# A change to a kernel

A Trainium2 kernel in Tile for eight cores. Each change is traced through the code before it is run; then its result is given, and at the end why.

## The inputs

From the reference program:

~~~python
D_MODEL = 2048
BATCH = 1
SEQ = 256
DEPTH = 2
CHUNK = 64
Q_BLOCK = 128
N_A = DEPTH // 2
N_B = DEPTH - N_A
RWKV_HEAD = 64
RWKV_HEADS = D_MODEL // RWKV_HEAD
DECAY_LORA = max(32, int(round(1.8 * D_MODEL ** 0.5 / 32)) * 32)
AAA_LORA = max(32, int(round(1.8 * D_MODEL ** 0.5 / 32)) * 32)
GN_EPS = 64e-5
DIFF_HEADS = D_MODEL // 256
DIFF_HEAD_DIM = D_MODEL // DIFF_HEADS // 2
SUBLN_EPS = 1e-5
DEEPNORM_ALPHA = (2.0 * DEPTH) ** 0.25
DEEPNORM_BETA = (8.0 * DEPTH) ** -0.25
LN_EPS = 1e-5
DEPTH_2 = 1
N_META = 16
POOL_WIDTH = D_MODEL // 2
POOL_WINDOWS = (2, 4, 8, 16)
N_POOL_GROUPS = len(POOL_WINDOWS)
POOL_GROUP_DIM = POOL_WIDTH // N_POOL_GROUPS
CONV_WIDTH = D_MODEL // 2
CONV_KERNEL = 31
D_FF = 4 * D_MODEL
IN_COLS = POOL_WIDTH + 2 * CONV_WIDTH + 2 * D_MODEL
RMS_EPS = 1e-6
_drawn_inputs = setup_float32
def setup_float32(seed=0):
    out = dict(first_inputs(seed))
    for name, value in second_inputs(seed + 1).items():
        if name != "x":
            out[name + "_2"] = value
    return out
def setup_float32(seed=0):
    import zlib
    import numpy as np
    out = dict(_drawn_inputs(seed))
    spreads = {}
    factors = {'a_mu_lora': 5.28,
     'a_w1': 8.0,
     'a_w2': 8.0,
     'a_k_k': 7.893,
     'a_k_a': 5.662,
     'a_gn_g': 5.921,
     'a_gn_b': 22.965,
     'b_lambda': 8.0,
     'b_subln_g': 7.82,
     'ln_b': 3.906,
     'b_dw_2': 3.358,
     'conv_ln_b_2': 6.52}
    for name, (base, spread) in spreads.items():
        noise = np.random.default_rng([zlib.crc32(name.encode()), seed]).standard_normal(out[name].shape)
        drawn = base * np.exp(spread * noise) if base else spread * noise
        out[name] = __import__('jax').numpy.asarray(drawn.astype(out[name].dtype))
    for name, factor in factors.items():
        out[name] = (out[name] * factor).astype(out[name].dtype)
    return out
def setup_inputs():
    return {k: jnp.asarray(v).astype(jnp.bfloat16) for k, v in setup_float32(0).items()}
~~~

## The kernel

This version passes the check below. Parts that the changes do not touch are left out, as marked.

~~~python
import math
import ml_dtypes
import numpy as np
import concourse.bass as bass
from concourse import mybir
A = mybir.ActivationFunctionType
O = mybir.AluOpType
X = mybir.AxisListType.X
BF = mybir.dt.bfloat16
F32 = mybir.dt.float32
R8 = ("core_a", "core_b", "hbm")
G8 = [list(range(8))]
ALPHA = 4.0 ** 0.25
LAM0 = 0.8 - 0.6 * math.exp(-0.3)
KC = 38.8
EM = math.exp(-0.5)
def input_shard_spec():
    last = (None, None, R8)
    return {
        "a_w_in": (None, None, None, R8),
        "a_w0": (None, R8), "a_w2": last, "a_a0": (None, R8), "a_a2": last,
        "a_k_k": (None, R8), "a_k_a": (None, R8), "a_r_k": (None, R8, None),
        "a_gn_g": (None, R8), "a_gn_b": (None, R8), "a_w_out": (None, R8, None),
        "w_k_shared": (None, R8), "w_v_shared": (None, R8),
        "b_w_out": (None, R8, None), "w_pool_out_2": last, "w_dw_2": last, "b_dw_2": (None, R8),
        "w_conv_out_2": last, "conv_ln_g_2": (None, R8), "conv_ln_b_2": (None, R8), "w_o_2": (None, R8, None), "w_up_2": last,
        "w_down_2": (None, R8, None),
    }
# ... lines 29 to 65 left out
def kernel(tc, ins, outs):
    nc = tc.nc
    V, S, P, T, D = nc.vector, nc.scalar, nc.gpsimd, nc.tensor, nc.sync
# ... lines 69 to 72 left out
    HX = (0, 1)
    with tc.sbuf_pool(name="wp", bufs=1) as wp, tc.sbuf_pool(name="kp", bufs=1) as kp, \
# ... lines 75 to 78 left out
        NB = {}
        def ps(shape, dt=F32):
            return pp.tile(shape, dt, name="ps", tag="ps")
        NB = dict(xs=2, Mo0=2, Mo1=2, Mo2=2, RB=2, KA=2, RK=2, gat=2, sb=2, f=2, sga=2, dc=2, oy=2, m_=2, zf=2, aT=2,
                  xg=2, e_=2, gs2=2, os=2)
        def tmp(shape, dt=BF, tag=None, bufs=None):
            return cur["tp"].tile(shape, dt, name=tag, tag=tag, bufs=bufs or NB.get(tag, 1))
        def mm(out, l, r, a=True, z=True):
            return T.matmul(out, lhsT=l, rhs=r, start=a, stop=z)
        def pin(inst):
            tc.keep_in_program_order(inst)
        def fill(n, src):
            p_ = ps([128, src.shape[1]])
            for _ in range(n):
                pin(mm(p_[:], src[:, 0:128], src))
        def tt(e, out, a, b, op):
            return e.tensor_tensor(out=out, in0=a, in1=b, op=op)
        def ts(e, out, a, s1, op0, s2=None, op1=None):
            if op1 is None:
                e.tensor_scalar(out=out, in0=a, scalar1=s1, scalar2=None, op0=op0)
            else:
                e.tensor_scalar(out=out, in0=a, scalar1=s1, scalar2=s2, op0=op0, op1=op1)
        def act(out, in_, f, **k):
            return S.activation(out=out, in_=in_, func=f, **k)
        def kpv(ap):
            return ap.rearrange("(k p) c -> p k c", p=128)
        def pkv(ap):
            return ap.rearrange("(p k) c -> p k c", p=128)
        def wload(t, src, n, dim=1):
            st = t.shape[1] // n
            for i in range(n):
                D.dma_start(out=t[:, i * st:(i + 1) * st, :], in_=src[:, i * st:(i + 1) * st, :])
        for t in ("sgd", "sgc", "aa", "cs", "pex", "piv", "kk"):
            tmp([128, 2, 256], F32, t)
        xt = wp.tile([128, 2, 2048], BF, name="xt", tag="xt")
# ... lines 114 to 116 left out
        mk = kp.tile([128, 14, 128], BF, name="mk")
        md = masks_d[:, :].rearrange("p (m c) -> p m c", c=128)
        P.dma_start(out=mk[:, 0, :], in_=md[:, 0, :])
        (I_, MD, MO16, MO32, MO64, MDT, MS, MI, MIN, BLK, O2048, O1024, O256, HM) = [mk[:, i, :] for i in range(14)]
        MOFF = [MO16, MO32, MO64]
        mub = kp.tile([128, 6, 16], BF, name="mub")
        P.dma_start(out=mub[:, 4:6, :], in_=ins["a_mu_lora"][0].rearrange("s (p k) -> p s k", k=16))
        P.dma_start(out=mub[:, 0:4, :], in_=ins["a_mu_proj"][0].rearrange("s (p k) -> p s k", k=16))
        rows = kp.tile([128, 2, 128], BF, name="rows")
        V.memset(rows[:], 0.0)
        fill(14, rows[:].rearrange("p a c -> p (a c)"))
        rowe = kp.tile([16, 128], BF, name="rowe")
# ... lines 129 to 137 left out
        lora = wp.tile([128, 4, 16, 96], BF, name="lora", tag="lora")
# ... lines 139 to 141 left out
        xwb = wp.tile([128, 16384], BF, name="xw", tag="w32b")
# ... lines 143 to 145 left out
        xsb = wp.tile([128, 4, 16, 256], BF, name="xsb", tag="big")
# ... lines 147 to 151 left out
        w2 = wp.tile([96, 256], BF, name="w2")
        a2 = wp.tile([96, 256], BF, name="a2")
        w32a = wp.tile([128, 4, 16, 256], BF, name="w32a", tag="w32a")
        wload(w32a[:, 1], pkv(ins["a_w_in"][0][1]), 2)
        D.dma_start(out=w2[:], in_=ins["a_w2"][0])
        D.dma_start(out=a2[:], in_=ins["a_a2"][0])
        wload(w32a[:, 0], pkv(ins["a_w_in"][0][0]), 2)
        D.dma_start(out=mk[:, 1:, :], in_=md[:, 1:, :])
        for i in (2, 3):
            wload(w32a[:, i], pkv(ins["a_w_in"][0][i]), 2)
        gnb = tmp([128, 2, 256], BF, "gnb")
        D.dma_start(out=gnb[:, 0, :], in_=ins["a_gn_g"][:, :].to_broadcast([128, 256]))
        D.dma_start(out=gnb[:, 1, :], in_=ins["a_gn_b"][:, :].to_broadcast([128, 256]))
        bdr = kp.tile([1, 128], BF, name="bdr")
        D.dma_start(out=bdr[:], in_=ins["b_dw_2"][:, :])
        wo1 = wp.tile([128, 2, 2048], BF, name="wo1", tag="wo")
        wload(wo1, kpv(ins["a_w_out"][0]), 2)
        core = kp.tile([128, 640], F32, name="core")
        D.dma_start(out=core[:], in_=core_d[bass.ds(pid_s, 1), :, :].rearrange("o p c -> p (o c)"))
        full = {}
        fr = [0, 0]
        for k, sl, src, n in (("ln_g0", 0, ins["ln_g"][0], 16), ("ln_b0", 0, ins["ln_b"][0], 16),
                              ("ln_g1", 0, ins["ln_g"][1], 16), ("ln_b1", 0, ins["ln_b"][1], 16),
                              ("g_pre", 0, ins["g_pre_mix_2"][0], 16), ("g_post", 0, ins["g_post_mix_2"][0], 16),
                              ("g_pml", 0, ins["g_pre_mlp_2"][0], 16), ("g_pom", 0, ins["g_post_mlp_2"][0], 16),
                              ("dw", 1, ins["w_dw_2"][0].flatten(), 31), ("subln", 1, ins["b_subln_g"][0], 2), ("pscale", 1, ins["pool_scale_2"][0], 8),
                              ("lam", 1, ins["b_lambda"][0].flatten(), 4)):
            D.dma_start(out=rows[fr[sl]:fr[sl] + n, sl, :], in_=src.rearrange("(r c) -> r c", c=128))
            full[k] = (sl, fr[sl], n)
            fr[sl] += n
        wo2 = wp.tile([128, 2, 2048], BF, name="wo2", tag="lora")
        wload(wo2, kpv(ins["b_w_out"][0]), 2)
        wgp = wp.tile([128, 2, 8, 256], BF, name="wgp", tag="xt")
        wgr, wpo = wgp[:, 0], wgp[:, 1]
        D.dma_start(out=wgr, in_=ins["w_pool_grp_2"][0].rearrange("g c d -> (g c) d").rearrange("(k p) d -> p k d", p=128))
        D.dma_start(out=wpo, in_=kpv(ins["w_pool_out_2"][0]))
        cst = kp.tile([128, 6], F32, name="cst")
        for i, v in enumerate((1e-5, 64e-5, 1e-6, KC, -KC, 12.0 * math.log(2.0))):
            V.memset(cst[:, i:i + 1], v)
        EPS5, GNE, EPS6, CKC, CNKC, CLN = [cst[:, i:i + 1] for i in range(6)]
        ones32 = kp.tile([128, 128], F32, name="ones32")
        V.memset(ones32[:], 1.0)
        o2k32 = kp.tile([128, 128], F32, name="o2k32")
        V.memset(o2k32[:], 1.0 / 2048)
        muf = kp.tile([128, 6, 16], F32, name="muf")
        V.tensor_copy(muf[:], mub[:])
        for h in HX:
            for b in range(2):
                pt = ps([128, 8, 128], BF)
                for i in range(8):
                    k = b * 8 + i
                    T.transpose(pt[:, i, :], xt[:, h, k::16], I_)
                o = xT[:, b * 8:b * 8 + 8, 2 + 128 * h:130 + 128 * h]
                if b:
                    act(o, pt[:], A.Copy)
                else:
                    V.tensor_copy(o, pt[:])
        def own_c(k, j):
            return vE[:, own[k] + j:own[k] + j + 1]
        def sig(out, in_ap, shape, bias=None, tag="sgc"):
            c = tmp(shape, F32, tag)
            if bias is None:
                ts(V, c[:], in_ap, -40.0, O.max)
            else:
                for j in range(2):
                    ts(V, c[:, j], in_ap[j], bias[j], O.add, -40.0, O.max)
            act(c[:], c[:], A.Exp, scale=-1.0)
            act(c[:], c[:], A.Ln, bias=1.0)
            act(out, c[:], A.Exp, scale=-1.0)
        for i, w in enumerate((w1, a1)):
            tt(P, w1m[:, i], w, mub[:, 4 + i, :].unsqueeze(2).to_broadcast([128, 16, 96]), O.mult)
        x_ = xT[:, :, 2:258]
        for h in HX:
            hs = slice(128 * h, 128 * h + 128)
            tt(V, xx[:, :, hs], xT[:, :, 1 + 128 * h:129 + 128 * h], x_[:, :, hs], O.subtract)
        vE = kp.tile([128, 16], F32, name="vE")
        pt = ps([128, 16], BF)
        T.transpose(pt[:], rowe[:], mk[0:16, 0, 0:16])
        V.tensor_copy(vE[:], pt[:])
        um0 = kp.tile([128, 16, 16], BF, name="um0")
        def meta_prep():
            tt(V, mss[:, 0:1], mss[:, 0:1], mss[:, 1:2], O.add)
            act(mss[:, 0:1], mss[:, 0:1], A.Ln, scale=1.0 / 2048, bias=EPS6[0:16])
            act(mss[:, 0:1], mss[:, 0:1], A.Exp, scale=-0.5)
            ts(V, mt, mt, mss[:, 0:1], O.mult)
            pt = ps([128, 16, 16], BF)
            for k in range(16):
                i_ = T.transpose(pt[:, k, :], mt[:, k * 128:(k + 1) * 128], mk[0:16, 0, 0:16])
                if k == 0:
                    pin(i_)
            act(um0[:], pt[:], A.Copy)
        xs = {}
        def mix(i):
            m_ = xsb[:, i]
            for k in range(16):
                if i == 1 or i == 0 and k % 4:
                    ts(V, m_[:, k, :], xx[:, k, :], muf[:, i, k:k + 1], O.mult)
                else:
                    act(m_[:, k, :], xx[:, k, :], A.Copy, scale=muf[:, i, k:k + 1])
            for b in range(2):
                sl = slice(8 * b, 8 * b + 8)
                tt(P if i == 2 else V, m_[:, sl, :], m_[:, sl, :], x_[:, sl, :], O.add)
            return m_
        pl = [ps([96, 256]) for _ in range(2)]
        for i, w in enumerate((w1, a1)):
            for k in range(16):
                mm(pl[i][:], w[:, k, :], x_[:, k, :], k == 0, False)
            for k in range(16):
                mm(pl[i][:], w1m[:, i, k, :], xx[:, k, :], False, k == 15)
        xs[1] = mix(1)
        th = tmp([96, 256], F32, "ysq", 2)
        ts(V, th[:], pl[0][:], -20.0, O.max)
        act(th[:], th[:], A.Exp, scale=-2.0)
        act(th[:], th[:], A.Ln, bias=1.0)
        act(th[:], th[:], A.Exp, scale=-1.0)
        mss = tmp([16, 2], F32, "mss")
        junk = tmp([16, 1024], BF, "RB")
        for i in range(2):
            pin(act(junk[:], mt[:, i * 1024:(i + 1) * 1024], A.Square, accum_out=mss[:, i:i + 1]))
        thb = tmp([96, 2, 256], BF, "kr")
        ts(V, thb[:, 0, :], th[:], 2.0, O.mult, -1.0, O.add)
        V.tensor_copy(thb[:, 1, :], pl[1][:])
        pz = [[ps([128, 256]) for j in range(2)] for _ in range(2)]
        def lora2():
            for i, w in enumerate((w2, a2)):
                for j in range(2):
                    mm(pz[i][j][:], w[:, j * 128:(j + 1) * 128], thb[:, i, :])
        def projT(i, m_):
            pj = [ps([128, 256]) for j in range(2)]
            for j in range(2):
                if j and i == 1:
                    lora2()
                for k in range(16):
                    mm(pj[j][:], w32a[:, i, k, j * 128:(j + 1) * 128], m_[:, k, :], k == 0, k == 15)
            return pj
        pj = projT(1, xs[1])
        sg = tmp([128, 2, 256], F32, "sgd")
        sig(sg[:], [p[:] for p in pz[0]], [128, 2, 256], [own_c("a_w0", j) for j in range(2)])
        aa = tmp([128, 2, 256], F32, "aa")
        sig(aa[:], [p[:] for p in pz[1]], [128, 2, 256], [own_c("a_a0", j) for j in range(2)])
        cs = tmp([128, 2, 256], F32, "cs")
        for j in range(2):
            for h in HX:
                hs = slice(128 * h, 128 * h + 128)
                V.tensor_tensor_scan(out=cs[:, j, hs], data0=ones32[:], data1=sg[:, j, hs], initial=0.0, op0=O.mult, op1=O.add)
        tt(V, sg[:], cs[:], sg[:], O.subtract)
        pe = tmp([128, 2], F32, "pe")
        act(pe[:], cs[:, :, 127], A.Exp, scale=-EM)
        pex = tmp([128, 2, 256], F32, "pex")
        act(pex[:], sg[:], A.Exp, scale=-EM, bias=CKC)
        piv = tmp([128, 2, 256], F32, "piv")
        act(piv[:], cs[:], A.Exp, scale=EM, bias=CNKC)
        act(cs[:], cs[:], A.Exp, scale=-EM, bias=CKC)
        rkb = tmp([128, 2, 4], BF, "rkb")
        for j in range(2):
            ts(V, rkb[:, j, :], HM[:, 4 * j:4 * j + 4], own_c("a_r_k", j), O.mult)
        omka = tmp([128, 2], F32, "omka")
        ts(V, omka[:], vE[:, own["a_k_a"]:own["a_k_a"] + 2], -1.0, O.mult, 1.0, O.add)
        PL = tmp([128, 2, 128], F32, "PL")
        for j in range(2):
            ts(V, PL[:, j], BLK, pe[:, j:j + 1], O.mult)
        xs[0] = mix(0)
        kk = tmp([128, 2, 256], F32, "kk")
        kr = tmp([128, 2, 256], BF, "kr")
        for j in range(2):
            ts(V, kk[:, j], pj[j][:], own_c("a_k_k", j), O.mult)
            act(kr[:, j], pj[j][:], A.Copy)
        ksq = tmp([128, 2, 256], BF, "ksq")
        act(ksq[:], kk[:], A.Square)
        pjr = projT(0, xs[0])
        pn = ps([128, 2, 256])
        for j in range(2):
            mm(pn[:, j, :], BLK, ksq[:, j, :])
        rn = tmp([128, 2, 256], F32, "sgc")
        ts(V, rn[:], pn[:], 1e-24, O.max)
        act(rn[:], rn[:], A.Ln, scale=float(2 ** 24))
        act(rn[:], rn[:], A.Exp, scale=-0.5, bias=CLN)
        tt(V, kk[:], kk[:], rn[:], O.mult)
        xs[2] = mix(2)
        k2 = tmp([128, 2, 256], F32, "k2")
        for j in range(2):
            ts(P, k2[:, j], aa[:, j], own_c("a_k_a", j), O.mult, omka[:, j:j + 1], O.add)
        tt(P, k2[:], k2[:], kr[:], O.mult)
        AR = tmp([128, 2, 2, 256], BF, "AR")
        BT = tmp([128, 2, 256], BF, "BT")
        KT = tmp([128, 2, 256], BF, "KT")
        tt(V, AR[:, :, 0, :], kk[:], pex[:], O.mult)
        tt(V, kk[:], kk[:], aa[:], O.mult)
        tt(V, BT[:], kk[:], piv[:], O.mult)
        tt(P, KT[:], k2[:], piv[:], O.mult)
        wgm = xsb[:, 3]
        for b in range(2):
            sl = slice(8 * b, 8 * b + 8)
            pin(tt(P, wgm[:, sl, :], w32a[:, 3, sl, :], mub[:, 3, sl].unsqueeze(2).to_broadcast([128, 8, 256]), O.mult))
        rk = tmp([128, 2, 256], BF, "ksq")
        for j in range(2):
            tt(V, AR[:, j, 1, :], pjr[j][:], cs[:, j], O.mult)
            pin(tt(V, rk[:, j], k2[:, j], pjr[j][:], O.mult))
        Vt = tmp([128, 2, 4, 64], BF, "Vt")
        B1 = tmp([128, 2, 4, 64], F32, "B1")
        G1 = tmp([128, 2, 4, 64], F32, "G1")
        St = tmp([128, 2, 2, 64], BF, "St")
        yTs = kp.tile([128, 2, 2, 128], BF, name="yTs")
        def vproj():
            for h in HX:
                hs = slice(128 * h, 128 * h + 128)
                pj = ps([128, 256])
                for k in range(16):
                    mm(pj[:], xs[2][:, k, hs], w32a[:, 2, k, :], k == 0, k == 15)
                act(Vt[:, h].rearrange("p a b -> p (a b)"), pj[:], A.Copy)
        def bonus():
            bon = tmp([128, 2, 4], F32, "bon")
            for h in HX:
                hs = slice(128 * h, 128 * h + 128)
                pb = ps([128, 4])
                for j in range(2):
                    mm(pb[:], rk[:, j, hs], rkb[:, j, :], j == 0, j == 1)
                V.tensor_copy(bon[:, h], pb[:])
                tt(P, B1[:, h], Vt[:, h], bon[:, h].unsqueeze(2).to_broadcast([128, 4, 64]), O.mult)
                b1f = B1[:, h].rearrange("p a b -> p (a b)")
                tt(P, b1f, b1f, gnb[:, 1, :], O.add)
        def gproj():
            pg = []
            for h in HX:
                pj = ps([128, 256])
                pg.append(pj)
                for k in range(16):
                    mm(pj[:], x_[:, k, 128 * h:128 * h + 128], w32a[:, 3, k, :], k == 0, False)
            yield
            for h in HX:
                hs = slice(128 * h, 128 * h + 128)
                pj = pg[h]
                for k in range(16):
                    i_ = mm(pj[:], xx[:, k, hs], wgm[:, k, :], False, k == 15)
                    if k % 4 == 0:
                        pin(i_)
                    if k % 4 == 3 and k < 15:
                        yield
                gs = tmp([128, 256], F32, "ysq", 2)
                sig(gs[:], pj[:], [128, 256], tag="sgg")
                tt(V, gs[:], gs[:], pj[:], O.mult)
                b1f = B1[:, h].rearrange("p a b -> p (a b)")
                tt(P, b1f, b1f, gs[:], O.mult)
                tt(P, G1[:, h].rearrange("p a b -> p (a b)"), gs[:], gnb[:, 0, :], O.mult)
        def b4(m, n=2):
            return m.unsqueeze(1).to_broadcast([128, n, 128])
        vproj()
        gp = gproj()
        next(gp)
        pair = {}
        scr = [w32a[:, i].rearrange("p (t n) (m c) -> p t (n m) c", t=8, c=128) for i in HX]
        for k in ("Dm", "DT", "AB", "D2", "D2T", "D4", "D4T", "D8"):
            i = len(pair)
            pair[k] = scr[1][:, 2 * i:2 * i + 2] if i < 4 else scr[0][:, 2 * i - 8:2 * i - 6]
        for k, t in (("A1", "sgd"), ("A2", "sgc"), ("A4", "aa"), ("XT0", "cs"), ("X0", "pex"), ("XT1", "piv"), ("X1", "kk"),
                     ("XT2", "k2"), ("RB", "RB"), ("KA", "KA"), ("RK", "RK"), ("XT3", "XT3"), ("X2", "X2")):
            pair[k] = tmp([128, 2, 4, 128], BF, t)
        Mo = tmp([128, 2, 3, 4, 128], BF, "Mo")
        def wkv(h, q):
            hs = slice(128 * h, 128 * h + 128)
            r_ = slice(64 * q, 64 * q + 64)
            u = {k: t[:, h, 2 * q:2 * q + 2, :] for k, t in pair.items()}
            def step(lr, rr, tag, acc=None, eng="a"):
                p_ = ps([128, 2, 128])
                for j in range(2):
                    if acc is not None and eng == "a":
                        mm(p_[:, j, :], I_, acc[:, j, :], True, False)
                    mm(p_[:, j, :], lr[:, j, :], rr[:, j, :], acc is None or eng != "a", True)
                o = u[tag] if tag in u else tmp([128, 2, 128], BF, tag, 4)[:]
                if eng == "a":
                    act(o, p_[:], A.Copy)
                elif acc is not None:
                    tt(V, o, p_[:], acc, O.add)
                else:
                    V.tensor_copy(o, p_[:])
                return o
            pab = ps([128, 2, 128])
            pba = ps([128, 2, 2, 128])
            for j in range(2):
                mm(pab[:, j, :], AR[r_, j, 0, hs], BT[r_, j, hs])
                mm(pba[:, j], BT[r_, j, hs], AR[r_, j, :, hs])
            tt(V, u["Dm"], pab[:], b4(MD), O.mult)
            tt(V, u["DT"], pba[:, :, 0, :], b4(MDT), O.mult)
            act(u["AB"], pab[:], A.Copy)
            tt(V, u["A1"], b4(I_), u["DT"], O.subtract)
            tt(V, u["RB"], pba[:, :, 1, :], b4(MIN), O.mult)
            for l in range(3):
                tt(P, Mo[:, h, l, 2 * q:2 * q + 2, :], u["AB"], b4(MOFF[l]), O.mult)
            yield
            D2 = step(u["DT"], u["Dm"], "D2")
            D2T = step(u["Dm"], u["DT"], "D2T")
            yield
            D4 = step(D2T, D2, "D4")
            D4T = step(D2, D2T, "D4T")
            A2 = step(D2, u["A1"], "A2", u["A1"])
            yield
            D8 = step(D4T, D4, "D8")
            A4 = step(D4, A2, "A4", A2, "v")
            yield
            XT = step(D8, A4, "XT0", A4)
            pka = ps([128, 2, 2, 128])
            for j in range(2):
                mm(pka[:, j], KT[r_, j, hs], AR[r_, j, :, hs])
            tt(V, u["KA"], pka[:, :, 0, :], b4(MS), O.mult)
            tt(V, u["RK"], pka[:, :, 1, :], b4(MI), O.mult)
            yield
            px = ps([128, 2, 128], BF)
            for j in range(2):
                T.transpose(px[:, j, :], XT[:, j, :], I_)
            Xn = u["X0"]
            V.tensor_copy(Xn, px[:])
            for l in range(3):
                Z = step(Mo[:, h, l, 2 * q:2 * q + 2, :], XT, "Z")
                yield
                XT2 = step(Xn, Z, "XT%d" % (l + 1), XT)
                if l < 2:
                    Xn = step(Z, Xn, "X%d" % (l + 1), Xn, "v")
                XT = XT2
                yield
        kt_ = tmp([128, 2, 2, 128], BF, "kt_")
        def ktok():
            pt = ps([128, 2, 2, 128], BF)
            for j in range(2):
                T.transpose(pt[:, 0, j, :], KT[:, j, 0:128], I_)
                T.transpose(pt[:, 1, j, :], BT[:, j, 0:128], I_)
            act(kt_[:, 0], pt[:, 0], A.Copy)
            act(kt_[:, 1], pt[:, 1], A.Copy, scale=-1.0)
        def wtail(h):
            hs = slice(128 * h, 128 * h + 128)
            ix = lambda n: 2 * (n % 2) + n // 2
            KA, RK, RB, XT = [pair[k][:, h] for k in ("KA", "RK", "RB", "XT3")]
            r64 = lambda n: slice(64 * (n % 2), 64 * (n % 2) + 64)
            pw = ps([128, 4, 64])
            for n in range(4):
                mm(pw[:, n, :], KA[:, ix(n), :], Vt[:, h, n, :], True, h == 0)
                if h:
                    mm(pw[:, n, :], AR[:, n // 2, 0, hs], St[:, n // 2, n % 2, :], False, True)
            W_ = tmp([128, 4, 64], BF, "W_")
            V.tensor_copy(W_[:], pw[:])
            pu = ps([128, 4, 64])
            for n in range(4):
                mm(pu[:, n, :], XT[:, ix(n), :], W_[:, n, :])
            U_ = tmp([128, 4, 64], BF, "U_", 2)
            act(U_[:], pu[:], A.Copy)
            if h == 0:
                pS = ps([128, 2, 128])
                for j in range(2):
                    vv = Vt[:, h, 2 * j:2 * j + 2, :].rearrange("p a b -> p (a b)")
                    uu = U_[:, 2 * j:2 * j + 2, :].rearrange("p a b -> p (a b)")
                    mm(pS[:, j, :], kt_[:, 0, j, :], vv, True, False)
                    mm(pS[:, j, :], kt_[:, 1, j, :], uu, False, True)
                tt(V, St[:].rearrange("p a b c -> p a (b c)"), pS[:], PL[:], O.mult)
            py = ps([128, 4, 64])
            for n in range(4):
                mm(py[:, n, :], RK[:, ix(n), :], Vt[:, h, n, :], True, False)
                mm(py[:, n, :], RB[:, ix(n), :], U_[:, n, :], False, h == 0)
                if h:
                    mm(py[:, n, :], AR[:, n // 2, 1, hs], St[:, n // 2, n % 2, :], False, True)
            yield
            ysq = tmp([128, 4, 64], F32, "ysq", 2)
            act(ysq[:], py[:], A.Square)
            st = tmp([128, 2, 4], F32, "st", 2)
            V.tensor_reduce(out=st[:, 0, :], in_=py[:], axis=X, op=O.add)
            V.tensor_reduce(out=st[:, 1, :], in_=ysq[:], axis=X, op=O.add)
            ts(V, st[:], st[:], 1.0 / 64, O.mult)
            var = tmp([128, 4], F32, "var", 2)
            tt(V, var[:], st[:, 0, :], st[:, 0, :], O.mult)
            tt(V, var[:], st[:, 1, :], var[:], O.subtract)
            act(var[:], var[:], A.Ln, bias=GNE)
            act(var[:], var[:], A.Exp, scale=-0.5)
            tt(V, ysq[:], py[:], st[:, 0, :].unsqueeze(2).to_broadcast([128, 4, 64]), O.subtract)
            tt(V, ysq[:], ysq[:], G1[:, h], O.mult)
            tt(V, ysq[:], ysq[:], var[:].unsqueeze(2).to_broadcast([128, 4, 64]), O.mult)
            yo = kp.tile([128, 4, 64], BF, name="yo%d" % h)
            tt(V, yo[:], ysq[:], B1[:, h], O.add)
            yield
            pt = ps([128, 2, 128], BF)
            for j in range(2):
                i_ = T.transpose(pt[:, j, :], yo[:, 2 * j:2 * j + 2, :].rearrange("p a b -> p (a b)"), I_)
                if not j:
                    pin(i_)
            V.tensor_copy(yTs[:, h], pt[:])
            yield
        def drive(gens):
            gens = list(gens)
            while gens:
                for g in list(gens):
                    if next(g, "end") == "end":
                        gens.remove(g)
        wk = [wkv(h, q) for h in HX for q in range(2)]
        def wgo(seq, g_on=True):
            for c in seq:
                for g in wk[:2] if c == "a" else wk[2:]:
                    next(g, 0)
                if g_on:
                    next(gp, 0)
        wgo("a", False)
        meta_prep()
        xo = kp.tile([128, 2, 16, 16], BF, name="xo")
        pt = ps([128, 2, 16, 16], BF)
        for h in HX:
            for k in range(16):
                i_ = T.transpose(pt[:, h, k, :], xo_t[:, h, k * 128:(k + 1) * 128], mk[0:16, 0, 0:16])
                if k == 0:
                    pin(i_)
        act(xo[:], pt[:], A.Copy)
        wgo("ab", False)
        bonus()
        ktok()
        vT = kp.tile([128, 2, 128], F32, name="vT")
        for s_ in range(2):
            pt = ps([128, 128], BF)
            T.transpose(pt[:], rows[:, s_, :], I_)
            act(vT[:, s_, :], pt[:], A.Copy)
        def vec(k):
            s_, c, n = full[k]
            return vT[:, s_, c:c + n]
        def gate(ap, src):
            P.tensor_copy(out=ap, in_=src)
        def coll(dst, src, h, **kw):
            with tc.collective(replica_groups=G8, shared_outs=[dst], sems=1, stream="h%d" % h) as cc:
                inc = cc.remote_dma_broadcast_einops(dst, src, remote_sem=cc.sems[0], **kw)
                cc.wait_inc(cc.sems[0], inc, acquire=[dst])
        def ag_tok(src, h, tag="xg"):
            g_ = tmp([128, 8, 16, 16], BF, tag)
            coll(g_[:], src[:], h, repeat="R p k t -> S p R k t")
            return g_
        def bt(stat, n):
            return stat.unsqueeze(1).to_broadcast([128, n, stat.shape[1]])
        def g16(k):
            return vec(k).unsqueeze(2).to_broadcast([128, 16, 16])
        def rt(ap):
            return ap.rearrange("p (r t) -> p r t", t=16)
        w32f = w32a[:].rearrange("p i k c -> p i (k c)")
        def reduce_tok(w, rhs, nk, h, first=False, split=False):
            sb, rv = [w32f[:, 2 + i, 2048 * h:2048 * h + 2048].rearrange("p (r k t) -> p r k t", r=8, k=16) if first else
                      tmp([128, 8, 16, 16], BF, ("sb", "gat")[i])[:] for i in range(2)]
            for b in range(4):
                p_ = ps([128, 4, 128])
                for c in range(4):
                    kt = 4 * b + c
                    for k in range(nk):
                        mm(p_[:, c, :], w[:, k, kt * 128:(kt + 1) * 128], rhs[:, k, :], k == 0, k == nk - 1)
                o = sb[:, :, 4 * b:4 * b + 4, :].rearrange("p s k t -> p k s t")
                i_ = p_[:].rearrange("p k (s t) -> p k s t", t=16)
                if b % 2:
                    act(o, i_, A.Copy)
                else:
                    V.tensor_copy(o, i_)
                if split and b < 3:
                    yield
            cur["rv%d" % h] = rv
            coll(rv, sb, h, rearrange="R p S k t -> S p R k t")
            yield
            pf = ps([128, 16, 16])
            for r in range(8):
                i_ = mm(pf[:].rearrange("p k t -> p (k t)"), I_, rv[:, r].rearrange("p k t -> p (k t)"), r == 0, r == 7)
                if r == 0:
                    pin(i_)
            cur["pf%d" % h] = pf
        def stats(z, h, eps, mean):
            sq = tmp([128, 16, 16], F32, "ssq")
            act(sq[:], z, A.Square)
            sr = tmp([128, 2, 16], F32, "ssr")
            n = 2 if mean else 1
            if mean:
                V.tensor_reduce(out=sr[:, 1, :], in_=z.rearrange("p k t -> p t k"), axis=X, op=O.add)
            V.tensor_reduce(out=sr[:, 0, :], in_=sq[:].rearrange("p k t -> p t k"), axis=X, op=O.add)
            p_ = ps([128, 2, 16])
            pin(mm(p_[:, 0:n, :].rearrange("p a t -> p (a t)"), o2k32[:], sr[:, 0:n, :].rearrange("p a t -> p (a t)")))
            o = tmp([128, 2, 16], F32, "sso", 2)
            if mean:
                V.tensor_copy(o[:, 1, :], p_[:, 1, :])
                tt(V, o[:, 0, :], o[:, 1, :], o[:, 1, :], O.mult)
                tt(V, o[:, 0, :], p_[:, 0, :], o[:, 0, :], O.subtract)
                act(o[:, 0, :], o[:, 0, :], A.Ln, bias=eps)
            else:
                act(o[:, 0, :], p_[:, 0, :], A.Ln, bias=eps)
            act(o[:, 0, :], o[:, 0, :], A.Exp, scale=-0.5)
            return o[:, 1, :], o[:, 0, :]
        def resid_ln(pf, base, gk, bk, h, out, outb=None):
            zf = tmp([128, 16, 16], F32, "zf")
            V.scalar_tensor_tensor(out=zf[:], in0=base, scalar=ALPHA, in1=pf[:], op0=O.mult, op1=O.add)
            mu, rs = stats(zf[:], h, EPS5, True)
            tt(V, zf[:], zf[:], bt(mu, 16), O.subtract)
            tt(V, zf[:], zf[:], g16(gk), O.mult)
            tt(V, zf[:], zf[:], bt(rs, 16), O.mult)
            if outb is not None:
                tt(V, outb, zf[:], g16(bk), O.add)
            tt(V, out, zf[:], g16(bk), O.add)
        def rms(z, gk, h, out):
            zg = tmp([128, 16, 16], F32, "zg", 1)
            _, rs = stats(z, h, EPS6, False)
            tt(V, zg[:], z, g16(gk), O.mult)
            tt(V, out, zg[:], bt(rs, 16), O.mult)
        def colproj(w, g, c0, nt=16):
            p_ = ps([128, 2, 128])
            for j in range(2):
                for k in range(nt):
                    mm(rt(p_[:, j, :]) if nt == 16 else p_[:, j, :], w[:, k, c0 + j * 128:c0 + (j + 1) * 128], g(k), k == 0, k == nt - 1)
            return p_
        sln = kp.tile([128, 2], F32, name="sln")
        ts(V, sln[:], vec("subln"), 1.0 - LAM0, O.mult)
        kT = kp.tile([128, 2, 256], BF, name="kT")
        vS = kp.tile([128, 2, 256], BF, name="vS")
        x1s = kp.tile([128, 2, 16, 16], F32, name="x1s", tag="x1s")
        x2s = kp.tile([128, 2, 16, 16], F32, name="x2s")
        xgs, ups, res = {}, {}, {}
        def glu(u_, n, dst):
            pv = ps([128, 2, 128])
            for i in range(2):
                for k in range(16):
                    o = pv[:, i, 0:n]
                    mm(rt(o) if n == 128 else o, wi2[:, k, 128 + 128 * i:256 + 128 * i], u_(k), k == 0, k == 15)
            c = tmp([128, 128], F32, "csc")
            ts(V, c[:, 0:n], pv[:, 1, 0:n], -40.0, O.max)
            act(c[:, 0:n], c[:, 0:n], A.Exp, scale=-1.0)
            act(c[:, 0:n], c[:, 0:n], A.Ln, bias=1.0)
            act(c[:, 0:n], c[:, 0:n], A.Exp, scale=-1.0)
            tt(V, dst, c[:, 0:n], pv[:, 0, 0:n], O.mult)
        dgs = {}
        def seg(h):
            hs = slice(128 * h, 128 * h + 128)
            yield from reduce_tok(wo1, yTs[:, h], 2, h, True)
            yield
            xb = tmp([128, 16, 16], BF, "xb", 2)
            resid_ln(cur["pf%d" % h], xo[:, h], "ln_g0", "ln_b0", h, x1s[:, h], xb[:])
            xg = xgs[h] = ag_tok(xb, h)
            yield
            g = lambda k: xg[:, :, k, :]
            pk = colproj(w32b[:, 1], g, 0)
            act(kT[:, :, hs], pk[:], A.Copy)
            yield
            pq = colproj(w32b[:, 0], g, 0)
            qT = tmp([128, 2, 128], BF, "qT")
            act(qT[:], pq[:], A.Copy, scale=128.0 ** -0.5)
            nk = 128 * (h + 1)
            bias = core[:, 0:128] if h == 0 else core[:, 128:384]
            e_ = tmp([128, 2, 256], F32, "e_")
            nm = tmp([128, 2, 2], F32, "nm", 2)
            for m in range(2):
                pS = ps([128, 256])
                mm(pS[:, 0:nk], qT[:, m, :], kT[:, m, 0:nk])
                tt(V, e_[:, m, 0:nk], pS[:, 0:nk], bias, O.add)
                V.tensor_reduce(out=nm[:, m, 0:1], in_=e_[:, m, 0:nk], axis=X, op=O.max, negate=True)
                act(e_[:, m, 0:nk], e_[:, m, 0:nk], A.Exp, bias=nm[:, m, 0:1], accum_out=nm[:, m, 1:2])
            yield
            pv = colproj(w32b[:, 2], g, 0)
            vc = tmp([128, 2, 128], BF, "vc")
            V.tensor_copy(vc[:], pv[:])
            yield
            rc = tmp([128, 2], F32, "rc", 2)
            V.reciprocal(rc[:], nm[:, :, 1])
            tt(V, rc[:, 1:2], rc[:, 1:2], nlam[:], O.mult)
            ts(V, e_[:, 1, 0:nk], e_[:, 1, 0:nk], rc[:, 1:2], O.mult)
            at = tmp([128, 256], BF, "at")
            V.scalar_tensor_tensor(out=at[:, 0:nk], in0=e_[:, 0, 0:nk], scalar=rc[:, 0:1], in1=e_[:, 1, 0:nk], op0=O.mult, op1=O.add)
            yield
            pg = colproj(w32b[:, 3], g, 0)
            yield
            pt = ps([128, 2, 128], BF)
            for b in range(h + 1):
                T.transpose(pt[:, b, :], at[:, b * 128:(b + 1) * 128], I_)
            aT = tmp([128, 2, 128], BF, "aT")
            V.tensor_copy(aT[:, 0:h + 1], pt[:, 0:h + 1])
            pv = ps([128, 2, 128], BF)
            for j in range(2):
# ... lines 719 to 736 left out
            act(rs[:], pr[:], A.Ln, bias=EPS5)
            act(rs[:], rs[:], A.Exp, scale=-0.5)
            tt(V, gs[:], gs[:], bt(rs[:], 2), O.mult)
            oy = tmp([128, 2, 128], BF, "oy")
# ... lines 741 to 765 left out
            for k in range(31):
                mm(pc[:], apad[:, 128 * h + k:128 * h + k + 128], diag[:, k, :], k == 0, False)
            mm(pc[:], oneb[:], bdr[:], False, True)
            ct = tmp([128, 128], F32, "ct", 2)
            act(ct[:], pc[:], A.Copy, accum_out=ds[:, 64:65])
            csq = tmp([128, 128], F32, "tz")
            act(csq[:], pc[:], A.Square, accum_out=ds[:, 65:66])
            pd = ps([128, 128])
            if h == 0:
                mm(pd[:], zmt[:], bmt[:], True, False)
            else:
                mm(pd[:], zS[:, 0, :], band[:, 1, :], True, False)
            mm(pd[:], zS[:, h, :], band[:, 0, :], False, True)
            V.tensor_copy(ds[:, 0:64].bitcast(BF), pd[:])
            dg = dgs[h] = tmp([128, 8, 66], F32, "e_")
# ... lines 781 to 783 left out
            def gates(i):
                pg = colproj(wi2, u, 384 + 256 * i)
                sig(sga[:, i], pg[:], [128, 2, 128], tag="sgg2")
# ... lines 787 to 794 left out
            act(va[:], va[:], A.Ln, bias=EPS5)
            act(va[:], va[:], A.Exp, scale=-0.5)
            cn = tmp([128, 128], BF, "cn")
            ts(V, cn[:], ct[:], sm[:, 0:1], O.subtract, va[:], O.mult)
# ... lines 799 to 803 left out
            ts(V, c1_[:], tz[:], -40.0, O.max)
            act(c1_[:], c1_[:], A.Exp, scale=-1.0)
            act(c1_[:], c1_[:], A.Ln, bias=1.0)
            act(c1_[:], c1_[:], A.Exp, scale=-1.0)
            cb_ = tmp([128, 128], BF, "cb")
            tt(V, cb_[:], c1_[:], tz[:], O.mult)
# ... lines 810 to 856 left out
            for n, (lo, hi) in enumerate(((0, 4), (4, 8), (8, 12), (12, 16))):
# ... lines 858 to 860 left out
                o = os_[:, lo * 128:hi * 128]
                i_ = pt[:, 0:hi - lo].rearrange("p a b -> p (a b)")
                if n % 2:
                    act(o, i_, A.Copy)
                else:
                    V.tensor_copy(o, i_)
            og = wp.tile([16, 8, 2048], BF, name="og%d" % h, tag=("w32a", "w32b")[h])
            ov = outs[0][0, 128 * h:128 * h + 128, :].rearrange("(r t) c -> t r c", t=16)
            cl = [slice(1024 * b, 1024 * b + 1024) for b in range(2)]
            with tc.collective(replica_groups=G8, shared_outs=[og[:, :, c] for c in cl], sems=2, stream="h%d" % h) as cc:
                incs = [cc.remote_dma_broadcast_einops(og[:, :, c], os_[:, c], remote_sem=cc.sems[b], repeat="R p c -> S p R c")
# ... lines 872 to 880 left out
        def run(seq):
            for c in seq.split():
                if c[0] == "~":
                    fill(int(c[1:]), mk[:, 0:4, :].rearrange("p a c -> p (a c)"))
                    continue
                h = int(c[0].isupper())
                assert names[done[h]] == c.lower(), (names[done[h]], c)
                done[h] += 1
                next((ga, gb)[h])
        def wpiece(c0, col, n, dep):
            gate(wi2[0:1, 0, c0:c0 + 1], dep)
            D.dma_start(out=wi2[:, :, c0:c0 + n], in_=wi[:, :, bass.ds(pid_s * n + col, n)])
        def first(t):
            return t[0:1, 0, 0, 0:1]
        def load(t, src, lo, hi, by, dep):
            for i in range(lo, hi, by):
                gate(t[0:1, i, 0:1], dep)
                D.dma_start(out=t[:, i:i + by, :], in_=src[:, i:i + by, :])
        wgo("abaab")
        wgo("aab")
        for _ in gp:
            pass
        w32b = wp.tile([128, 4, 16, 256], BF, name="w32b", tag="w32b")
# ... lines 904 to 908 left out
        big = wp.tile([128, 16384], BF, name="big", tag="big")
        wi2 = big[:, 0:14336].rearrange("p (k c) -> p k c", k=16)
        wco = big[:, 14336:].rearrange("p (k c) -> p k c", k=8)
        wi = kpv(ins["w_in_2"][0])
        wgo("aabaab")
        wta, wtb = wtail(0), wtail(1)
        next(wta)
        wgo("b")
        next(wta)
        wgo("bbb")
        run("~4")
        next(wta)
        wgo("b")
        pin(tt(P, wpo, wpo, vec("pscale").unsqueeze(2).to_broadcast([128, 8, 256]), O.mult))
        run("a")
        run("~2")
        next(wtb)
        run("~2")
        next(wtb)
        c1.__exit__(None, None, None)
        c3 = tc.sbuf_pool(name="tp2", bufs=1, reuse_waits="tile")
        cur["tp"] = c3.__enter__()
        run("~3 b1 ~5")
        for i in range(2):
            wpiece(128 * i, 1024 * i, 128, first(cur["rv0"]))
        next(wtb)
        run("~3 b2")
        wgT, wcb = wgr, wpo
        for g in range(4):
            pt = ps([128, 2, 256], BF)
            for ct in range(2):
                for dt in range(2):
                    T.transpose(pt[:, dt, ct * 128:(ct + 1) * 128], wgr[:, 2 * g + ct, dt * 128:(dt + 1) * 128], I_)
            act(wgT[:, 2 * g:2 * g + 2, :], pt[:], A.Copy)
        for g in range(4):
            pc = ps([128, 2, 256])
            for ct in range(2):
                for dt in range(2):
                    mm(pc[:, ct, :], wgT[:, 2 * g + dt, ct * 128:(ct + 1) * 128], wpo[:, 2 * g + dt, :], dt == 0, dt == 1)
            act(wcb[:, 2 * g:2 * g + 2, :], pc[:], A.Copy)
        run("A")
        plm = kp.tile([128, 2], F32, name="plm")
# ... lines 951 to 953 left out
        pq = ps([128, 2])
        pin(mm(pq[:], ones32[:], plm[:]))
        le = kp.tile([128, 2], F32, name="le")
        act(le[:], pq[:], A.Exp)
        nlam = kp.tile([128, 1], F32, name="nlam")
# ... lines 959 to 964 left out
        w_up = wp.tile([128, 16, 1024], BF, name="w_up", tag="w32a")
# ... lines 966 to 970 left out
        wo3 = wp.tile([128, 2, 2048], BF, name="wo3", tag="wo")
# ... lines 972 to 975 left out
        for k in range(0, 31, 8):
            n = min(8, 31 - k)
            gate(diag[0:1, k, 0:1], first(cur["rv0"]))
            tt(P, diag[:, k:k + n, :], I_.unsqueeze(1).to_broadcast([128, n, 128]),
               dwc[:, k:k + n].unsqueeze(2).to_broadcast([128, n, 128]), O.mult)
        run("e0 C2 D0 e1 C3g C3")
        band = kp.tile([128, 2, 128], BF, name="band")
        V.tensor_copy(band[:].rearrange("p a b -> p (a b)"), core[:, 384:640])
        um = kp.tile([128, 16, 16], BF, name="um")
        tt(V, um[:], um0[:], g16("g_pre"), O.mult)
        apad = kp.tile([128, 286], BF, name="apad")
        P.memset(apad[:, 0:14], 0.0)
        zmt = kp.tile([16, 128], BF, name="zmt")
# ... lines 989 to 992 left out
        bmt = kp.tile([16, 128], BF, name="bmt")
        P.dma_start(out=bmt[:], in_=band[112:128, 1, :])
        glu(lambda k: um[:, k, :], 16, apad[:, 14:30])
        zS = kp.tile([128, 2, 128], BF, name="zS")
        oneb = kp.tile([1, 128], BF, name="oneb")
# ... lines 998 to 1001 left out
        w_dn = wp.tile([128, 8, 2048], BF, name="w_dn", tag="w32b")
# ... lines 1003 to 1006 left out
        hs_ = kp.tile([128, 2, 16, 16], F32, name="hs_", tag="x1s")
# ... lines 1008 to 1017 left out
~~~

## The check

Each version is built for the chip and then run in the instruction-level simulator with its race detector on. The run must end, and the outputs must be finite and agree with the reference within bounds. A version can fail by a data race, a semaphore race, a deadlock, NaN or inf, wrong values, a read of memory that it has not written, or a refusal by the build. The simulator fills memory that was never written with NaN and refuses most reads of bytes that still belong to an earlier tile. Tile gives a tile its slot at its first write; tiles of one tag take their slots in the order in which the code first writes them, while other ready work may be reordered; a deadlock over slots is found when the kernel is built.

## Change 1, to the kernel above

~~~diff
--- before.py
+++ after.py
@@ -340,9 +340,7 @@
         tt(V, BT[:], kk[:], piv[:], O.mult)
         tt(P, KT[:], k2[:], piv[:], O.mult)
         wgm = xsb[:, 3]
-        for b in range(2):
-            sl = slice(8 * b, 8 * b + 8)
-            pin(tt(P, wgm[:, sl, :], w32a[:, 3, sl, :], mub[:, 3, sl].unsqueeze(2).to_broadcast([128, 8, 256]), O.mult))
+        pin(tt(P, wgm[:, 0:8, :], w32a[:, 3, 0:8, :], mub[:, 3, 0:8].unsqueeze(2).to_broadcast([128, 8, 256]), O.mult))
         rk = tmp([128, 2, 256], BF, "ksq")
         for j in range(2):
             tt(V, AR[:, j, 1, :], pjr[j][:], cs[:, j], O.mult)
@@ -383,10 +381,11 @@
                 pj = pg[h]
                 for k in range(16):
                     i_ = mm(pj[:], xx[:, k, hs], wgm[:, k, :], False, k == 15)
-                    if k % 4 == 0:
+                    if k % 8 == 0:
                         pin(i_)
-                    if k % 4 == 3 and k < 15:
+                    if k == 7:
                         yield
+                yield
                 gs = tmp([128, 256], F32, "ysq", 2)
                 sig(gs[:], pj[:], [128, 256], tag="sgg")
                 tt(V, gs[:], gs[:], pj[:], O.mult)
@@ -396,6 +395,10 @@
         def b4(m, n=2):
             return m.unsqueeze(1).to_broadcast([128, n, 128])
         vproj()
+        for k in range(8, 16):
+            i_ = act(wgm[:, k, :], w32a[:, 3, k, :], A.Copy, scale=muf[:, 3, k:k + 1])
+            if k == 8:
+                pin(i_)
         gp = gproj()
         next(gp)
         pair = {}
@@ -546,6 +549,9 @@
                 if g_on:
                     next(gp, 0)
         wgo("a", False)
+        next(gp)
+        next(gp)
+        wgo("b", False)
         meta_prep()
         xo = kp.tile([128, 2, 16, 16], BF, name="xo")
         pt = ps([128, 2, 16, 16], BF)
@@ -555,7 +561,7 @@
                 if k == 0:
                     pin(i_)
         act(xo[:], pt[:], A.Copy)
-        wgo("ab", False)
+        wgo("a", False)
         bonus()
         ktok()
         vT = kp.tile([128, 2, 128], F32, name="vT")
~~~

### Trace

**Step 1, the hunks.**
- (a) The two pinned Pool products into `wgm` become one, on `wgm[:, 0:8, :]`. `wgm` is `xsb[:, 3]`, tag "big".
- (b) In `gproj` the pins fall on k = 0 and 8. The inner yields at k = 3, 7, 11 become one at k = 7, with a new yield after the loop. The PSUM tiles are `pg[0]` and `pg[1]`.
- (c) After `vproj()` eight ScalarE copies write `wgm[:, 8..15, :]` from `w32a[:, 3, k, :]`, scaled by `muf[:, 3, k:k+1]`. The first is pinned.
- (d) After `wgo("a", False)` come two `next(gp)` and `wgo("b", False)`.
- (e) `wgo("ab", False)` before `bonus()` becomes `wgo("a", False)`.

**Step 2, coverage of `wgm`.** Is every byte that the matmuls read written first? The reads are `wgm[:, k, :]` for k = 0..15. Pool writes k = 0..7: output [128, 8, 256], input `w32a[:, 3, 0:8, :]` of the same shape, `mub[:, 3, 0:8]` broadcast to [128, 8, 256]. ScalarE writes `for k in range(8, 16)`, so k = 8, middle 11, last 15. The union is 0..15 with no overlap. Both writers come before `gp = gproj()` in the code, and the reads come at the second `next(gp)` or later. Tile derives the read-after-write edges from accesses to the same tile, so PE waits for both engines.

**Step 3, the ScalarE operands.** Is the scale legal, and is its value the old one? `muf` is `kp.tile([128, 6, 16], F32)`, filled by `V.tensor_copy(muf[:], mub[:])` well earlier. Index 3 is below 6, and k:k+1 reaches 16 at k = 15. A `[128,1]` pointer scale on an ACTIVATE is what the Trainium skill's ScalarE page describes, with `out = func(scale * in + bias)`. Input and output are bf16 SBUF of shape [128, 256], and the partitions come from dim 0.

The value is bf16 weight times an fp32 copy of a bf16 mu, rounded to bf16. Pool multiplied the same two numbers. The channel for partition p and slot k is 16p + k, for `w32a` through `pkv` and for `mub` through "(p k)". The row scaled is therefore the right one, and `xx`, from the `xt[:, h, k::16]` transposes, agrees.

**Step 4, could `w32a[:, 3]` be overwritten before the copies?** The scratch of `wkv` is `scr = [w32a[:, i] ... for i in HX]`, so i = 0 and 1 only. `reduce_tok` with `first=True` uses `w32f[:, 2 + i, ...]`, thus index 3, but it runs in `run("a")`, long after. Its writes to that tile are tracked against the earlier reads. Index 3 is also read by the first half of `gproj`, which does not write it. No conflict here.

**Step 5, the generator by hand.**
- Call 1 (`next(gp)` after `gp = gproj()`): both `pg` tiles get 16 matmuls against `x_`, with start at k = 0 and stop False. Yield.
- Call 2 (after `wgo("a", False)`): h = 0, k = 0..7, pins at 0. Yield at k = 7.
- Call 3: h = 0, k = 8..15, pin at 8, stop at k = 15. Yield after the loop.

Neither bare `next` meets StopIteration.

`wgo("abaab")` has five letters and calls `next(gp, 0)` each time.
- Call 4: `sig` for h = 0, products into `B1` and `G1`, then h = 1, k = 0..7.
- Call 5: h = 1, k = 8..15.
- Call 6: `sig` for h = 1, end.

Calls 7 and 8 return the default 0. `for _ in gp` then finds nothing left. All work is emitted, and before `w32b` and `big` are declared.

**Step 6, is `B1` multiplied before `bonus()` creates it?** The danger is `tt(P, b1f, b1f, gs[:], O.mult)` in `gproj` running ahead of `tt(P, B1[:, h], Vt..., bon...)`. Calls 2 and 3 are made before `bonus()`. The yield added after the k loop stops call 3 short of `gs`. Call 4 comes in `wgo("abaab")`, after `bonus()`. The order of bonus, plus `gnb`, times gate is kept. Without that new yield the result would have read unwritten `B1`.

**Step 7, accumulation groups.** Between call 1 and call 3, `pg[0]` is an open group while `wkv` matmuls with `start=True` run. By the PSUM page a `first_mm` clears bits over a whole bank on the written quadrants. Each `ps` tile is padded to its own bank, and two live tiles do not share one. `pg[h]` stays live until `sig` and the `tt` that read it. The bits of `pg[0]` therefore survive.

**Step 8, PSUM slots.** Does the new order hold more banks? Two are held by `pg` from call 1. `pg[0]` is now freed at call 4, the first letter of "abaab"; before, it was freed at the fourth letter, as h = 0 needed four steps (yields at k = 3, 7, 11, then the end). `pg[1]` was freed in the final drain or just before: eight h-steps against five letters leave three for "aab". It is now freed at the third letter of "abaab". Both holds shrink.

The moved "b" stage opens `pab` and `pba` per generator; `pab` is emptied by V and ScalarE instructions and `pba` by V instructions, in the same stage. The number of `ps` buffers is in the left-out lines, but the peak in code order is not raised by any of this.

**Step 9, the `wkv` count.** Before: a, ab, abaab, ... After: a, b, a, abaab, ... Group a still has two stages and group b one when `bonus()` is reached. Later strings are unchanged, so `XT3` is complete at the same call as before. The first b stage reads `AR`, `BT` for h = 1 and writes halves `[:, 1]` of pair tiles that the a stage already opened. Tags such as "sgd" (A1) and "RB" are first written in the same order.

**Step 10, a cycle through the pins?** PE pin k = 8 waits for the ScalarE copies. The pinned copy k = 8 follows the `Vt` copy of h = 1, which waits for `vproj` matmuls that stand before in PE code. PE pin k = 0 waits for the Pool product, which needs `w32a[:, 3]` and `mub`. The pinned transposes in `meta_prep` and `xo` follow later on PE, and nothing before them reads `um0` or `xo`. Every edge points back in code order.

**Step 11, SBUF tags.** No tile is added. `gs` uses "ysq" with two buffers: `th`, then the two `gs`, then `ysq`, the same order as before. `big` takes the slot of `xsb` after the last `wgm` read, which is call 5.

**Step 12, weighing.** No fault was found. The riskiest new access is the `gproj` read of `wgm[:, 8:16, :]`, now written by another engine; it is closed by `for k in range(8, 16)` standing ahead of `gp = gproj()`. The nearest trap, `B1` before `bonus()`, is closed by the yield after the loop. What is left is scheduler behaviour around the pins and the unseen buffer count. The expectation is that the version passes.

Verdict before the run: it passes the check (chance of passing: 91 in 100).

### Result

The version passed the check.

## Why change 1 passed

A near version read memory that it had not written, or went out of bounds:

~~~text
concourse.bass_interp.WorkerFailure: Worker process crashed during simulation: 1 (exit code 1), 2 (exit code 1), 3 (exit code 1), 4 (exit code 1), 5 (exit code 1), 6 (exit code 1), 7 (exit code 1), 8 (exit code 1)
Worker 1 raised RuntimeError: Attempt to read data for sbuf tensor B1_540 (id: 54) accessed memory that's uninitialized
(The other workers' errors are in this exception's `raised`, and on stderr.)
~~~

From that version to this one:

~~~diff
--- before.py
+++ after.py
@@ -386,4 +386,5 @@
                     if k == 7:
                         yield
+                yield
                 gs = tmp([128, 256], F32, "ysq", 2)
                 sig(gs[:], pj[:], [128, 256], tag="sgg")
@@ -561,5 +562,5 @@
                     pin(i_)
         act(xo[:], pt[:], A.Copy)
-        wgo("a")
+        wgo("a", False)
         bonus()
         ktok()
~~~

The weak place is `tt(P, b1f, b1f, gs[:], O.mult)` in `gproj`, which reads `B1` while `bonus()` alone gives it its first value. Tile adds an edge only from accesses already issued, so the code must issue `bonus()` first. The message supplies the rule: a read of `B1_540` that is "uninitialized" stops the run.

In the near version call 1 of `gp` does the `x_` matmuls. The first bare `next(gp)` does k = 0..7 for h = 0. The second does k = 8..15 and, with no yield after the loop, runs on into `sig` and the `B1` product, before `bonus()`. Its `wgo("a")` would then step `gp` a fourth time, finishing h = 1 and reading the other half of `B1`, still before `bonus()`.

The passing version stops call 3 at the yield after the k loop, and `wgo("a", False)` keeps `gp` still until `bonus()` has been issued. Call 4 is the first letter of `wgo("abaab")`. Both lines are needed: with the yield but with `wgo("a")`, call 4 would issue the h = 0 product too early (not run).

The split of `wgm` also holds: Pool writes slots 0..7 and ScalarE 8..15, all issued ahead of `gp = gproj()`.

On a chip. No chip run of this version is shown, and a pass in the simulator leaves that open.

The trace in hindsight. Step 6 decided it; the near version's message confirms its claim that without the new yield unwritten `B1` is read. Step 12 credits the yield alone, which is incomplete: `wgo("a", False)` is needed as well, since one more step of `gp` there would be call 4. Step 6 relies on it where it places call 4 in `wgo("abaab")`, but does not name it.

Step 8 is false in "eight h-steps against five letters leave three": the old `gproj` needed seven such steps, because the fourth ran the h = 0 tail and k = 0..3 of h = 1. Two were left, and `pg[1]` was released at the second letter of `wgo("aab")`, not in the drain. That both holds shrink stays true.

Steps 8 and 12 left the number of `ps` buffers open, and step 12 the scheduler's behaviour around the pins; the pass settles both for the build and the simulator.

To carry over. When yields in a generator are regrouped or its `next` calls moved, count which call reaches each read of a tile that a later-called function first writes, and check both the yield and every driver that steps the generator before then.
